# A change to a kernel

A Trainium2 kernel in raw Bass. Each change is traced through the code before it is run; then its result is given, and at the end why.

## The inputs

From the reference program:

~~~python
D_MODEL = 1024
BATCH = 1
SEQ = 512
DEPTH = 1
DEC_BATCH = 8
DEC_SEQ = 1
PAST_LEN = 2048
PAGE_SIZE = 128
MLA_HEADS = 8
MLA_NOPE = 64
MLA_ROPE = 32
MLA_V = 64
MLA_Q_RANK = 384
MLA_KV_RANK = 256
MLA_ROW = MLA_KV_RANK + MLA_ROPE
DSA_HEADS = 8
DSA_KV_HEADS = 2
DSA_HEAD_DIM = 64
DSA_GROUP = DSA_HEADS // DSA_KV_HEADS
IDX_HEADS = 8
IDX_DIM = 64
TOPK_MAX = 256
D_MIX = MLA_HEADS * MLA_V + DSA_HEADS * DSA_HEAD_DIM
N_BUCKETS = 32
MAX_DISTANCE = 128
ROPE_THETA = 10000.0
D_FF = ((8 * D_MODEL + 3 * 256 - 1) // (3 * 256)) * 256
Q_BLOCK = 128
EPS = 1e-6
IN_SPLITS = (MLA_Q_RANK, MLA_KV_RANK, MLA_ROPE,
             DSA_HEADS * DSA_HEAD_DIM, DSA_KV_HEADS * DSA_HEAD_DIM, DSA_KV_HEADS * DSA_HEAD_DIM,
             IDX_HEADS * IDX_DIM, IDX_DIM, IDX_HEADS)
D_IN = sum(IN_SPLITS)
MLA_SCALE = (MLA_NOPE + MLA_ROPE) ** -0.5
DSA_SCALE = DSA_HEAD_DIM ** -0.5
IDX_SCALE = (IDX_DIM * IDX_HEADS) ** -0.5
kernel_name = 'hymba_mla_dsa_adaln_decode_step'
~~~

The reference program's inputs, by name, type and shape:

~~~text
x_prompt: float32 [1, 512, 1024]
x_sample: float32 [8, 1, 1024]
c_prompt: float32 [1, 1024]
c_sample: float32 [8, 1024]
cache_mla: float32 [1, 160, 128, 288]
cache_kv: float32 [1, 160, 128, 2, 2, 64]
cache_idx: float32 [1, 160, 128, 64]
page_table: int32 [8, 16]
rel_bias: float32 [32, 8]
w_ada: float32 [1, 1024, 6144]
b_ada: float32 [1, 6144]
g_norm_mix: float32 [1, 1024]
g_norm_ffn: float32 [1, 1024]
w_in: float32 [1, 1024, 2024]
g_q_lat: float32 [1, 384]
w_uq: float32 [1, 384, 8, 96]
g_kv_lat: float32 [1, 256]
w_ukv: float32 [1, 256, 8, 128]
g_mla_q_nope: float32 [1, 64]
g_mla_q_rope: float32 [1, 32]
g_mla_k_nope: float32 [1, 64]
g_mla_k_rope: float32 [1, 32]
g_dsa_q: float32 [1, 64]
g_dsa_k: float32 [1, 64]
g_out: float32 [1, 1024]
w_out: float32 [1, 1024, 1024]
w_ffn_in: float32 [1, 1024, 5632]
w_ffn_out: float32 [1, 2816, 1024]
~~~

## The kernel

This version passes the check below. Parts that the changes do not touch are left out, as marked.

~~~python
from contextlib import ExitStack
import numpy as np
import concourse.bass as bass
from concourse import mybir
F32 = mybir.dt.float32
F32R = mybir.dt.float32r
I32 = mybir.dt.int32
ALU = mybir.AluOpType
ACT = mybir.ActivationFunctionType
AXX = mybir.AxisListType.X
RMAX = bass.bass_isa.ReduceOp.max
RADD = bass.bass_isa.ReduceOp.add
D, SEQ, NB, PAST, PAGE = 1024, 512, 8, 2048, 128
NPG = PAST // PAGE
H, NOPE, ROPE, VD = 8, 64, 32, 64
QK = NOPE + ROPE
QR, KVR = 384, 256
ROW = KVR + ROPE
HD, IDX = 64, 64
TOPK_P, TOPK_S = min(256, SEQ // 4), min(256, (PAST + 1) // 4)
# ... lines 21 to 23 left out
T = SEQ + NB
HT = T // 2
KD = D // 128
KF = DFF // 128
MLA_SCALE = float(QK) ** -0.5
DSA_SCALE = float(HD) ** -0.5
IDX_SCALE = float(IDX * 8) ** -0.5
NEG = -1e30
TAKEN = -3e38
C_KV, C_KR, C_Q, C_K, C_V, C_QI, C_KI, C_WI = 384, 640, 672, 1184, 1312, 1440, 1952, 2016
G_MIX, G_FFN, G_OUT, G_QL, G_KVL, G_Q, G_KN, G_KR, G_DQ, G_DK, N_GAIN = 0, 8, 16, 24, 27, 29, 30, 30, 31, 32, 33
# ... lines 35 to 63 left out
    near = bucket(255 - np.arange(384))
    far = bucket(PAST - np.arange(PAST + 1))
    onehot = (np.concatenate([near, far])[None, :] == np.arange(NBUCK)[:, None]).astype(f)
    cext = np.zeros((128, 512), f)
# ... lines 68 to 89 left out
def build(nc, a, o):
    U = units()
    stack = ExitStack()
    with stack as ctx:
        place = {}
        def sb(name, shape, dt=F32):
            place[name] = (nc.sbuf_base + 31) // 32 * 32
            return ctx.enter_context(nc.sbuf_tensor(name, shape, dt))
# ... lines 98 to 100 left out
        def sem(name):
            if name not in sems:
                sems[name] = ctx.enter_context(nc.semaphore(name))
            return sems[name]
# ... lines 105 to 107 left out
        r1 = sb("r1", [128, 8320])
        qiz = sb("qiz", [128, 8, T])
        wring = sb("wring", [128, 5632])
        latT = sb("latT", [128, 2, T])
        kT = sb("kT", [128, T])
        vT = sb("vT", [128, T])
# ... lines 114 to 116 left out
        msk = sb("msk", [128, 1152])
# ... lines 118 to 122 left out
        gT = sb("gT", [128, N_GAIN + 48])
        epsc = sb("epsc", [128, 1])
        cext = sb("cext", [128, 512])
        wtok = sb("wtok", [128, 5, 8])
        psA = ctx.enter_context(nc.psum_tensor("psA", [128, 2, 2, 512], F32))
        psV = ctx.enter_context(nc.psum_tensor("psV", [128, 2, 2, 512], F32))
        ident, flip, ones = mats[:, 0, :], mats[:, 1, :], mats[:, 2, :]
        block64, block96, rot96 = mats[:, 3, :], mats[0:QK, 4, 0:QK], mats[0:QK, 5, 0:QK]
        qcat, kcat, qz = wide[:, 0:8, :], wide[:, 8:16, :], wide[:, 16:24, :]
# ... lines 132 to 139 left out
        sqx = r1[:, 0:KD * T].rearrange("p (k t) -> p k t", k=KD)
        sq = r1[:, 0:4 * T].rearrange("p (k t) -> p k t", k=4)
        raw = r1[:, 4 * T:6 * T].rearrange("p (k t) -> p k t", k=2)
        sd = r1[:, 8 * T:10 * T].rearrange("p (k t) -> p k t", k=2)
# ... lines 144 to 148 left out
        grow = r1[:, 7824:7856]
        hsq = [wring[:, x * 768:(x + 1) * 768] for x in range(2)]
# ... lines 151 to 157 stand in the diff
        A_SS = nA; nA += 1
# ... lines 159 to 170 left out
        IQ = [(qt, h) for qt in range(1, 4) for h in range(H)]
        STEP = [("q", t) for t in range(5)] + [("k", t) for t in range(4)]
        V_H = nV; nV += len(STEP)
        A_IQ, A_B = [], []
# ... lines 175 to 180 left out
        V_BIAS = nV; nV += 3
# ... lines 182 to 190 left out
        AT = [(g, qt, h) for g in range(2) for qt in range(4) for h in range(H)]
        A_PT, V_S = nA, nV
# ... lines 193 to 196 left out
        A_KD, V_SD = nA, nV
        nA += 4 * NB; nV += 2
# ... lines 199 to 205 stand in the diff
        nA += PADA; nV += PADV
        A_G, V_U = nA, nV
# ... lines 208 to 213 left out
        sS = r1[:, 3072:4608].rearrange("p (s n) -> p s n", s=3)
        sP = r1[:, 4608:6144].rearrange("p (s n) -> p s n", s=3)
# ... lines 216 to 221 stand in the diff
        by_sample = lambda x: wring[:, x * 136:(x + 1) * 136].rearrange("p (b s) -> p b s", b=NB)
        sct, key_i, key_hi, key_lo, above, equal, before = (by_sample(x) for x in range(7))
        as_int = lambda w: w.bitcast(I32)
        thr, cand, step_up, counts, room = (wring[:, 952 + 8 * x:960 + 8 * x] for x in range(5))
# ... lines 226 to 231 stand in the diff
        w1 = r1[:, 7168:8320]
# ... lines 233 to 237 left out
        small = sb("small", [128, 64])
# ... lines 239 to 246 left out
        ukT = hflat[0:64, 0:2048].rearrange("p (k n) -> p k n", k=2)
# ... lines 248 to 253 stand in the diff
        kx = [psV[:, x, :, 0:260] for x in range(2)]
        lps = [psA[:, x, 0, :] for x in range(2)]
        krps, ropeps, latp = psA[:, 0, 1, :], psA[:, 1, 1, 0:128], psA[:, 1, 1, 0:256]
        sq2 = [wring[:, 3072 + x * 512:3584 + x * 512] for x in range(2)]
        krow, krT, ropeS = wflat[:, 11264:11776], wring[:, 4096:4608], wring[:, 4608:4736]
        heads = lambda w: w.rearrange("p (h d) -> p h d", h=H)
# ... lines 260 to 276 left out
        odT = wflat[:, 10752:10816].rearrange("p (b h) -> p b h", b=NB)
# ... lines 278 to 283 stand in the diff
        yt = hT[:].rearrange("p a t -> p (a t)")[:, 0:2048].rearrange("p (s n) -> p s n", s=2)
# ... lines 285 to 312 left out
        sa = lambda n: psA[:, n % 2]
        sv = lambda n: psV[:, n % 2]
# ... lines 315 to 337 stand in the diff
        lat_turned, lat_high, lat_split, kx_full, kx_squared, kx_dotted, page_sums, ss_ready = (sem(x) for x in (
# ... lines 339 to 352 stand in the diff
        down_w = [sem(f"down_w{s}") for s in range(4)]
        down_used, w_high, w_split, x_high, x_split, a_high, a_split = (sem(x) for x in ("down_used", "w_high", "w_split", "x_high", "x_split", "a_high", "a_split"))
        h_squared, h_summed, h_root, h_ready, tab_loaded, gback_set = (sem(x) for x in ("h_squared", "h_summed", "h_root", "h_ready", "tab_loaded", "gback_set"))
# ... lines 356 to 462 left out
        def sp_tail(sp):
            wo = a["w_out"][0].rearrange("(k p) n -> p k n", p=128)
            wf = a["w_ffn_in"][0].rearrange("(k p) n -> p k n", p=128)
# ... lines 466 to 472 stand in the diff
            load(3, wo, 3 * 128)
# ... lines 474 to 511 left out
        def pe_program(pe):
# ... lines 513 to 752 left out
            for u in range(-1, NA + 2):
# ... lines 754 to 759 left out
                if u % 2 == 1 and 0 < u < NA:
                    pe.wait_ge(cnt_ready, u // 2 + 1)
                    pe.matmul(totals[:, 0:8], ones, counts, start=True, stop=True, skip_group_check=True).then_inc(cnt_total, 1)
                if 1 <= u <= NA:
# ... lines 764 to 782 stand in the diff
            pe.matmul(totals[:, 8:16], ones, ends[:, 0:8], start=True, stop=True, skip_group_check=True)
            pe.matmul(totals[:, 16:24], earlier, ends[:, 8:16], start=True, stop=True, skip_group_check=True).then_inc(cnt_total, 1)
            pe_decode(pe)
            pe_tail(pe)
        def pe_decode(pe):
# ... lines 788 to 815 left out
            def rope_turn(b):
# ... lines 817 to 822 stand in the diff
            def rope_product(b):
                pe.wait_ge(kr_taken, b + 1)
                if b >= 2:
                    pe.wait_ge(lat_out, b - 1)
                for c in range(4):
                    mm = pe.matmul(ropeps[:, c * 32:(c + 1) * 32], krT[:, c * 128:(c + 1) * 128], qrope[:, b, :], start=True, stop=True,
                                   skip_group_check=True)
                mm.then_inc(rope_full, 1)
            def weigh(b):
                pe.wait_ge(pm_ready, b + 1)
                pe.wait_ge(rope_taken, min(b + 2, NB))
                for j in range(NPG + 1):
                    rows = pgs[:, b % 2, j, 0:KVR] if j < NPG else tok[:, 4, 0:KVR]
# ... lines 836 to 845 stand in the diff
                b, j = divmod(m, NPG)
# ... lines 847 to 851 left out
                if j == 3:
# ... lines 853 to 858 stand in the diff
            pe.wait_ge(lat_out, NB)
            for k in range(2):
                for b in range(NB):
                    c = k * 64 + b * 8
                    mm = pe.matmul(sa(n)[:, 0, c:c + 8], olb[:, b, k * 128:(k + 1) * 128], sel[:, 64:72], start=True, stop=True,
                                   skip_group_check=True)
# ... lines 865 to 867 left out
            for h in range(H):
                for k in range(2):
                    mm = pe.matmul(sv(V_OV)[(h % 2) * 64:(h % 2) * 64 + 64, 0, (h // 2) * 8:(h // 2) * 8 + 8],
                                   wukv[:, k, h * 128 + 64:(h + 1) * 128], olT[:, k, :].rearrange("p (b h) -> p h b", b=NB)[:, h, :],
                                   start=(k == 0), stop=(k == 1), skip_group_check=True)
# ... lines 873 to 879 stand in the diff
# ... lines 880 to 919 left out
            for t in range(NB):
# ... lines 921 to 927 left out
                pe.matmul(psV[0:8, par, 1, 0:128], ptb[0:NB, par, NPG, :], tok[0:NB, 4, 416:544], start=False, stop=True,
                          skip_group_check=True).then_inc(d_pv, 1)
# ... lines 930 to 932 left out
            for b in range(NB):
# ... lines 934 to 947 stand in the diff
# ... lines 948 to 962 left out
# ... lines 963 to 969 stand in the diff
# ... lines 970 to 1010 left out
        def act_program(act):
# ... lines 1012 to 1121 left out
            def put_back(x):
                what, t = STEP[x]
# ... lines 1124 to 1130 stand in the diff
                if x < len(STEP):
# ... lines 1132 to 1155 left out
            A(ssnew[:], ssnew[:], ACT.Sqrt, scale=1.0 / NOPE, bias=epsc[0:NB]).then_inc(ssn_root, 1)
            act.wait_ge(idx_acc, len(IQ))
# ... lines 1158 to 1163 stand in the diff
                    g, qt, h = AT[u]
                    W = (qt + 1) * 128
# ... lines 1166 to 1184 stand in the diff
            A = nc.scalar.activation
# ... lines 1186 to 1214 left out
            def exps(b):
                act.wait_ge(shifted, b + 1)
                A(pm[b % 2], pm[b % 2], ACT.Exp, scale=MLA_SCALE).then_inc(p_exp, 1)
# ... lines 1218 to 1225 stand in the diff
            for m in range(G):
                b, j = divmod(m, NPG)
# ... lines 1228 to 1230 left out
                if j == 1:
# ... lines 1232 to 1237 stand in the diff
                        if b + 1 < NB:
# ... lines 1239 to 1254 left out
            for x in range(3):
                act.wait_ge(a_full, A_PD + x + 1)
                dst, rows = (ptd[:, x * 8:x * 8 + 8, :].rearrange("p j r -> p (j r)"), 128) if x < 2 else (ptd[0:NB, 16, :], NB)
                A(dst, sa(A_PD + x)[0:rows, 0, 0:(512 if x < 2 else 64)], ACT.Identity).then_inc(a_free, 1)
            for t, b in enumerate(V_ORDER):
                act.wait_ge(d_pv, t + 1)
                A(od[:, b, :], psV[0:8, t % 2, 1, 0:128], ACT.Identity).then_inc(d_out, 1)
            act.wait_ge(a_full, A_OD + 1)
# ... lines 1263 to 1275 stand in the diff
            act.wait_ge(a_full, A_SS2 + 1)
            A(halves(sd[:, 0, :]), sa(A_SS2)[:, :, 0:HT], ACT.Sqrt, scale=1.0 / D, bias=epsc[:]).then_inc(a_free, 1)
# ... lines 1278 to 1294 left out
        def dve_program(v):
# ... lines 1296 to 1311 left out
            def win_low(n):
# ... lines 1313 to 1320 stand in the diff
                    ada_bias(c - 1)
# ... lines 1322 to 1434 left out
            v.wait_ge(idx_acc, len(IQ))
# ... lines 1436 to 1443 stand in the diff
                v.tensor_copy(toep[:, j * 1024:(j + 1) * 1024], sv(n).rearrange("p b n -> p (b n)")).then_inc(v_free, 1)
# ... lines 1445 to 1457 left out
            for p0, c in ((0, 0), (64, 8)):
                for odd in range(2):
                    v.tensor_copy(w1v[p0:p0 + 64, :, c + odd:c + 8:2],
                                  qiz[odd * 64:odd * 64 + 64, odd:8:2, SEQ:T].rearrange("p h b -> p b h")).then_inc(w1_ready, 1)
# ... lines 1462 to 1467 stand in the diff
            v.wait_ge(v_full, V_WC + 1)
# ... lines 1469 to 1492 left out
            v.wait_ge(a_free, A_AQ + 1)
# ... lines 1494 to 1499 stand in the diff
            v.tensor_scalar(small[:, 41:42], small[:, 8:9], 0.0, None, ALU.mult).then_inc(irel_ready, 1)
            v.wait_ge(v_full, V_ISW + 1)
            v.tensor_copy(sct[:, :, 0:NPG].rearrange("p b (x two) -> p x b two", two=2),
# ... lines 1503 to 1516 stand in the diff
                link(v.tensor_scalar(as_int(key_i), as_int(sct), 31, -2 ** 31, ALU.arith_shift_right, ALU.bitwise_or))
                link(v.tensor_tensor(as_int(key_i), as_int(sct), as_int(key_i), ALU.bitwise_xor))
                link(v.tensor_scalar(as_int(above), as_int(key_i), 16, 0xFFFF, ALU.arith_shift_right, ALU.bitwise_and))
# ... lines 1520 to 1526 stand in the diff
                    link(v.tensor_scalar(cand, thr, bit, None, ALU.add))
                    link(v.tensor_tensor(above, keys, over(cand), ALU.is_ge))
                    v.tensor_reduce(counts, above, AXX, ALU.add).then_inc(cnt_ready, 1)
                    yield
                    v.wait_ge(cnt_total, k + 1)
                    link(v.tensor_scalar(step_up, totals[:, 0:8], TOPK_S - 0.5, bit, ALU.is_gt, ALU.mult))
                    link(v.tensor_tensor(thr, thr, step_up, ALU.add))
                    if k == 15:
                        link(v.tensor_tensor(above, key_hi, over(thr), ALU.is_gt))
                        link(v.tensor_tensor(equal, key_hi, over(thr), ALU.is_equal))
                        link(v.scalar_tensor_tensor(key_lo, key_lo, 1.0, equal, ALU.add, ALU.mult))
                        link(v.scalar_tensor_tensor(key_lo, above, 65537.0, key_lo, ALU.mult, ALU.add))
                        link(v.tensor_scalar(key_lo, key_lo, -1.0, None, ALU.add))
                        link(v.memset(thr, 0.0))
                    yield
                link(v.tensor_tensor(above, key_lo, over(thr), ALU.is_gt))
                link(v.tensor_tensor(equal, key_lo, over(thr), ALU.is_equal))
                v.tensor_reduce(ends[:, 0:8], above, AXX, ALU.add)
                v.tensor_reduce(ends[:, 8:16], equal, AXX, ALU.add).then_inc(cnt_ready, 1)
                v.wait_ge(cnt_total, STEPS + 1)
                link(v.tensor_copy(room, totals[:, 8:16]))
                v.tensor_tensor(room, room, totals[:, 16:24], ALU.add).then_inc(totals_read, 1)
                v.wait_ge(totals_read, 1)
                link(v.memset(before[:, :, 0:1], 0.0))
                for s in range(NPG):
                    link(v.tensor_tensor(before[:, :, s + 1:s + 2], before[:, :, s:s + 1], equal[:, :, s:s + 1], ALU.add))
                link(v.tensor_scalar(room, room, -1.0, float(TOPK_S), ALU.mult, ALU.add))
                link(v.tensor_tensor(before, before, over(room), ALU.is_lt))
# ... lines 1555 to 1594 stand in the diff
            dve_tail(v, link)
        def dve_decode(v, link):
# ... lines 1597 to 1621 left out
            def shift(b):
                v.wait_ge(gmax, b + 1)
                v.tensor_tensor(pm[b % 2], sfull[b % 2], hstat[:, 1, :].unsqueeze(1).broadcast_to([128, NPG + 1, 8]), ALU.subtract).then_inc(shifted, 1)
# ... lines 1625 to 1635 stand in the diff
                ins = v.memset(sfull[x][:, NPG, :], NEG)
            ins.then_inc(neg_set, 1)
            low_part(0)
            for m in range(G):
# ... lines 1640 to 1646 left out
                if b >= 1:
# ... lines 1648 to 1653 stand in the diff
            v.tensor_copy(mixT[:, 0:4, SEQ:T], sv(V_OV)[:, 0, 0:32].rearrange("p (k b) -> p k b", k=4)).then_inc(v_free, 1)
# ... lines 1655 to 1664 left out
            for x in range(2):
                n = V_SD + x
                v.wait_ge(v_full, n + 1)
# ... lines 1668 to 1681 stand in the diff
            link(v.reciprocal(small[0:64, 12:13], small[0:64, 10:11]))
# ... lines 1683 to 1701 left out
        def split_input(v, n, k):
            v.tensor_copy(xhigh[:, k:k + 4, :], hT[:, k:k + 4, :]).then_inc(x_high, 1)
# ... lines 1704 to 1716 stand in the diff
# ... lines 1717 to 1786 left out
        def pool_program(g):
# ... lines 1788 to 1808 left out
            for b in range(NB):
                if b >= 2:
                    g.wait_ge(a_full, A_IP + 2 * b - 2)
# ... lines 1812 to 1823 stand in the diff
# ... lines 1824 to 1832 left out
            for b in range(NB):
# ... lines 1834 to 1837 left out
# ... lines 1838 to 1843 stand in the diff
            g.wait_ge(lat_pv, NB)
# ... lines 1845 to 1881 left out
~~~

## The check

Each version is built for the chip and then run in the instruction-level simulator with its race detector on. The run must end, and the outputs must be finite and agree with the reference within bounds. A version can fail by a data race, a semaphore race, a deadlock, NaN or inf, wrong values, a read of memory that it has not written, or a refusal by the build. The simulator fills memory that was never written with NaN and refuses most reads of bytes that still belong to an earlier tile.

## Change 1, to the kernel above

~~~diff
--- before.py
+++ after.py
@@ -151,7 +151,7 @@
         htm = [wring[:, 1536 + x * 768:2304 + x * 768] for x in range(3)]
         hss = [wring[:, 3840 + x * 16:3856 + x * 16] for x in range(2)]
         hrt = wring[:, 3872:4128].rearrange("p (h d) -> p h d", h=H)
-        gback = sb("gback", [128, 2])
+        gback = sb("gback", [128, 3])
         halves = lambda ap: ap.rearrange("p (h t) -> p h t", h=2)
         nA = 0
         A_XT = [nA + i for i in range(7)]; nA += 7
@@ -199,7 +199,7 @@
         V_SN = nV; nV += 1
         A_PD = nA; nA += 3
         A_OD = nA; nA += 1
-        A_MIX = nA; nA += 2
+        A_MIX = nA; nA += 1
         V_OUT = nV; nV += 8
         A_SS2 = nA; nA += 1
         PADA, PADV = nA % 2, nV % 2
@@ -216,6 +216,10 @@
         sPT = r1[:, 6144:7680].rearrange("p (s n) -> p s n", s=3)
         ohn, g8, rbias = r1[0:32, 3072:3456], r1[0:8, 3456:3840], r1[0:32, 3840:3848]
         stat = sb("stat", [128, 3, 4])
+        lsum = [vT[:, x * 8:x * 8 + 8] for x in range(2)]
+        rsum, ss8 = vT[:, 16:24], vT[:, 24:32]
+        dump = r1[:, 0:512]
+        comb = [wring[:, 4098 + x * 512:4610 + x * 512] for x in range(2)]
         gated = sb("gated", [128, 2, 8])
         top8 = sb("top8", [128, 8])
         trev, toep = wring[:, 0:2048], wring[:, 2050:4098]
@@ -226,6 +230,7 @@
         ends = wring[:, 992:1008]
         earlier = wring[:, 1008:1136]
         totals = psA[:, 0, 1, :]
+        ptot = [wring[:, 1136 + x * 8:1144 + x * 8] for x in range(2)]
         ip = r1[:, 3848:5896].rearrange("p (s n) -> p s n", s=2)
         kiT = r1[:, 0:1024].rearrange("p (s n) -> p s n", s=2)
         irel = r1[:, 6144:7168]
@@ -248,6 +253,7 @@
         aqraw = hflat[:, 2048:2176]
         ssnew = sb("ssnew", [NB, 8])
         qflat = qiz[:].rearrange("p a t -> p (a t)")
+        otm = [qflat[:, x * 512:(x + 1) * 512] for x in range(8)]
         bm64, s64, ohf = r1[0:64, 0:2049], r1[0:64, 2049:4098], r1[0:32, 2049:4098]
         qs8 = r1[0:NB, 3072:3840]
         pgs = wflat[:, 0:9216].rearrange("p (s j n) -> p s j n", s=2, j=NPG)
@@ -278,6 +284,8 @@
         mask_rows = nc.dram_tensor("mask_rows", [NB, PAST + 1], F32, kind="Internal").ap()
         toepv = toep.rearrange("p (h n) -> p h n", h=H)
         mixT = hT
+        sqs = r1[:, 0:64].rearrange("p (k b) -> p k b", k=8)
+        rms8 = r1[:, 64:80].rearrange("p (g b) -> p g b", g=2)
         bias_rows = nc.dram_tensor("bias_rows", [8, 384], F32, kind="Internal").ap()
         MQ = {1: (0, 256), 2: (256, 640), 3: (640, 1152)}
         actT = wide[:, 0:KF, :]
@@ -315,23 +323,23 @@
         a_full, a_free, v_full, v_free = sem("a_full"), sem("a_free"), sem("v_full"), sem("v_free")
         in_loaded, const_loaded, wres_loaded = sem("in_loaded"), sem("const_loaded"), sem("wres_loaded")
         gain_loaded, sel_loaded = sem("gain_loaded"), sem("sel_loaded")
-        ada_full, ada_part, ada_sum, ada_done, c_zeroed, ada_first = (sem(x) for x in ("ada_full", "ada_part", "ada_sum", "ada_done", "c_zeroed", "ada_first"))
+        ada_full, ada_part, ada_sum, ada_done, c_zeroed = (sem(x) for x in ("ada_full", "ada_part", "ada_sum", "ada_done", "c_zeroed"))
         ada_w = [sem(f"ada_w{s}") for s in range(8)]
         ada_at = [wring[:, 0:2048], wring[:, 2048:4096], wflat[:, 0:2048], wflat[:, 2048:4096], r1[:, 5200:7248],
                   wukv[:].rearrange("p k n -> p (k n)"), wflat[:, 5720:7768], tok[:].rearrange("p a n -> p (a n)")[:, 0:2048]]
         aslot = lambda c: ada_at[c if c < 8 else 6 + c % 2].rearrange("p (k n) -> p k n", k=KD)
         win_w = [sem(f"win_w{s}") for s in range(4)]
-        c_silu, eps_set, amod_done, hT_scaled, hT_done = sem("c_silu"), sem("eps_set"), sem("amod_done"), sem("hT_scaled"), sem("hT_done")
-        zeroed, norm_done, rope_done, dve_chain, act_chain = sem("zeroed"), sem("norm_done"), sem("rope_done"), sem("dve_chain"), sem("act_chain")
+        c_silu, eps_set, hT_scaled, hT_done = sem("c_silu"), sem("eps_set"), sem("hT_scaled"), sem("hT_done")
+        zeroed, norm_done, rope_done, dve_chain = sem("zeroed"), sem("norm_done"), sem("rope_done"), sem("dve_chain")
         kr_spread, tokens_stored = sem("kr_spread"), sem("tokens_stored")
         sq_written = sem("sq_written")
-        idx_acc, bias_loaded, bias_out, trev_loaded, toep_done = sem("idx_acc"), sem("bias_loaded"), sem("bias_out"), sem("trev_loaded"), sem("toep_done")
-        mask_done, stats_ready, exp_done, p_ready, pv_done, o_free = (sem(x) for x in ("mask_done", "stats_ready", "exp_done", "p_ready", "pv_done", "o_free"))
-        mixed, sq2_written, x_new, h2_scaled, h2_done = (sem(x) for x in ("mixed", "sq2_written", "x_new", "h2_scaled", "h2_done"))
+        idx_acc, bias_loaded, bias_out, trev_loaded = sem("idx_acc"), sem("bias_loaded"), sem("bias_out"), sem("trev_loaded")
+        stats_ready, exp_done, pv_done, o_free = (sem(x) for x in ("stats_ready", "exp_done", "pv_done", "o_free"))
+        sq2_written, x_new, h2_scaled, h2_done = (sem(x) for x in ("sq2_written", "x_new", "h2_scaled", "h2_done"))
         y_stored = [sem(f"y_stored{s}") for s in range(2)]
         ptab_loaded, qs_gained, w1_ready, irel_ready, wz_ready, pn_ready = (sem(x) for x in (
             "ptab_loaded", "qs_gained", "w1_ready", "irel_ready", "wz_ready", "pn_ready"))
-        far_loaded, mask_out, mask_back, top_done, bm_ready = (sem(x) for x in ("far_loaded", "mask_out", "mask_back", "top_done", "bm_ready"))
+        far_loaded, mask_out, mask_back, top_done = (sem(x) for x in ("far_loaded", "mask_out", "mask_back", "top_done"))
         idx_pages = [sem(f"idx_pages{x}") for x in range(2)]
         mla_pages = [sem(f"mla_pages{x}") for x in range(2)]
         kv_rows = [sem(f"kv_rows{x}") for x in range(3)]
@@ -339,14 +347,18 @@
             "lat_turned", "lat_high", "lat_split", "kx_full", "kx_squared", "kx_dotted", "page_sums", "ss_ready"))
         kr_packed, kr_turned, kr_taken, rope_full, rope_taken, rope_read = (sem(x) for x in (
             "kr_packed", "kr_turned", "kr_taken", "rope_full", "rope_taken", "rope_read"))
-        aq_rounded, aq_done, qrope_zero, qrope_done, tab_high, tab_done, tab_q, ssn_ready, ssn_root = (sem(x) for x in (
-            "aq_rounded", "aq_done", "qrope_zero", "qrope_done", "tab_high", "tab_done", "tab_q", "ssn_ready", "ssn_root"))
+        aq_done, qrope_zero, qrope_done, tab_high, tab_done, tab_q, ssn_ready, ssn_root = (sem(x) for x in (
+            "aq_done", "qrope_zero", "qrope_done", "tab_high", "tab_done", "tab_q", "ssn_ready", "ssn_root"))
         smax, gmax, shifted, p_exp, psum_ready, gsum, pm_ready = (sem(x) for x in ("smax", "gmax", "shifted", "p_exp", "psum_ready", "gsum", "pm_ready"))
         lat_pv, lat_out, s64_ready, p64_exp, p64_ready, ptb_ready, d_pv, d_out = (sem(x) for x in (
             "lat_pv", "lat_out", "s64_ready", "p64_exp", "p64_ready", "ptb_ready", "d_pv", "d_out"))
         rows_ready = sem("rows_ready")
         new_score, new_in, cnt_ready, cnt_total = (sem(x) for x in ("new_score", "new_in", "cnt_ready", "cnt_total"))
         totals_read = sem("totals_read")
+        mask_cut, comb_ready, o_squared = (sem(x) for x in (
+            "mask_cut", "comb_ready", "o_squared"))
+        mix_root, mix_rec, mix_scaled, mix_turned, mix_taken, l_free = (sem(x) for x in (
+            "mix_root", "mix_rec", "mix_scaled", "mix_turned", "mix_taken", "l_free"))
         STEPS = 32
         mix_s, neg_set, new_sums = sem("mix_s"), sem("neg_set"), sem("new_sums")
         tail_w = [sem(f"tail_w{s}") for s in range(4)]
@@ -466,7 +478,7 @@
             wd = a["w_ffn_out"][0].rearrange("(k p) n -> p k n", p=128)
             def load(s, src, col):
                 sp.dma_start(pieces(wraw[s]), src[:, :, bass.ds(col, 128)]).then_inc(tail_w[s], 16)
-            sp.wait_ge(p_ready, len(AT))
+            sp.wait_ge(lat_pv, NB)
             for s in range(3):
                 load(s, wo, s * 128)
             sp.wait_ge(v_full, V_SD + 2)
@@ -764,19 +776,19 @@
                     g, qt, h = AT[u - 1]
                     n = A_PT + u - 1
                     pe.wait_ge(a_free, n - 1)
-                    pe.wait_ge(p_ready, u)
+                    pe.wait_ge(exp_done, u)
                     for kt in range(qt + 1):
                         mm = pe.transpose(sa(n)[:, 0, kt * 128:(kt + 1) * 128], sP[:, (u - 1) % 3, kt * 128:(kt + 1) * 128], ident)
                     mm.then_inc(a_full, 1)
                 if u >= 2:
                     g, qt, h = AT[u - 2]
-                    pair, p0 = (u - 2) // 2, (h % 2) * 64
+                    group = (u - 2) // 8
                     pe.wait_ge(a_free, A_PT + u - 1)
-                    if pair >= 2 and h % 2 == 0:
-                        pe.wait_ge(o_free, pair - 1)
+                    if group >= 2 and h == 0:
+                        pe.wait_ge(o_free, group - 1)
                     for kt in range(qt + 1):
                         vv = vm[:, kt, h * 64:(h + 1) * 64] if g == 0 else tok[:, kt, 416 + (h // 4) * 64:480 + (h // 4) * 64]
-                        mm = pe.matmul(psV[p0:p0 + 64, pair % 2, 1, 0:128], vv, sPT[:, (u - 2) % 3, kt * 128:(kt + 1) * 128],
+                        mm = pe.matmul(psV[:, group % 2, 1, h * 64:(h + 1) * 64], sPT[:, (u - 2) % 3, kt * 128:(kt + 1) * 128], vv,
                                        start=(kt == 0), stop=(kt == qt), skip_group_check=True)
                     mm.then_inc(pv_done, 1)
             pe.wait_ge(cnt_ready, STEPS + 1)
@@ -817,6 +829,7 @@
                 pe.wait_ge(kr_packed, b + 1)
                 if b >= 1:
                     pe.wait_ge(kr_taken, b)
+                    pe.wait_ge(mix_taken, min(2 * b, 8))
                 for c in range(4):
                     mm = pe.transpose(krps[:, c * 128:(c + 1) * 128], krow[:, c * 128:(c + 1) * 128], ident)
                 mm.then_inc(kr_turned, 1)
@@ -836,10 +849,18 @@
                     q = 32 * (j % 4)
                     mm = pe.matmul(latp[q:q + 32], pm32[b % 2][:, j, :], rows, start=(j < 4), stop=(j > NPG - 4), skip_group_check=True)
                 mm.then_inc(lat_pv, 1)
+            def mix_turn(x, b):
+                pe.wait_ge(mix_scaled, x + 1)
+                pe.wait_ge(kr_taken, b + 1)
+                if x >= 1:
+                    pe.wait_ge(mix_taken, x)
+                for c in range(4):
+                    mm = pe.transpose(krps[:, c * 128:(c + 1) * 128], otm[x][:, c * 128:(c + 1) * 128], ident)
+                mm.then_inc(mix_turned, 1)
             pe.wait_ge(totals_read, 1)
             pe.wait_ge(a_free, A_PT + len(AT))
             pe.wait_ge(v_free, V_S + len(AT))
-            pe.wait_ge(o_free, len(AT) // 2)
+            pe.wait_ge(o_free, len(AT) // 8)
             pe.wait_ge(qrope_done, 1)
             turn(0)
             for m in range(G):
@@ -853,6 +874,8 @@
                     rope_product(b)
                 if j == 7 and b >= 1:
                     weigh(b - 1)
+                if b < 4 and j in (9, 13):
+                    mix_turn(2 * b + j // 13, b)
             weigh(NB - 1)
             n = A_OL
             pe.wait_ge(a_free, n - 1)
@@ -873,7 +896,7 @@
             mm.then_inc(v_full, 1)
             pe.wait_ge(far_loaded, 16)
             pe.wait_ge(pn_ready, 2)
-            pe.wait_ge(o_free, len(AT) // 2)
+            pe.wait_ge(o_free, len(AT) // 8)
             for x in range(3):
                 n = V_BF + x
                 pe.wait_ge(v_free, n - 1)
@@ -934,14 +957,13 @@
                 mm = pe.transpose(sa(n)[:, 0, b * 8:b * 8 + 8], od[:, b, :], ident[0:8, 0:8])
             mm.then_inc(a_full, 1)
         def pe_tail(pe):
+            n = A_MIX
+            pe.wait_ge(sq2_written, 1)
+            pe.wait_ge(a_free, n - 1)
             for g in range(2):
-                n = A_MIX + g
-                pe.wait_ge(sq2_written, 4 * g + 4)
-                pe.wait_ge(a_free, n - 1)
-                for hf in range(2):
-                    for k in range(4):
-                        mm = pe.matmul(sa(n)[:, hf, 0:HT], ones, sqx[:, 4 * g + k, hf * HT:(hf + 1) * HT], start=(k == 0), stop=(k == 3))
-                mm.then_inc(a_full, 1)
+                for k in range(4):
+                    mm = pe.matmul(sa(n)[:, 0, g * 8:g * 8 + 8], ones, sqs[:, 4 * g + k, :], start=(k == 0), stop=(k == 3), skip_group_check=True)
+            mm.then_inc(a_full, 1)
             def passes(low, high, src, out, k0=0, nk=KD, last=KD, need=None):
                 for k in range(nk):
                     if need is not None and k % need[1] == 0:
@@ -963,7 +985,7 @@
             out_turn(1)
             n = A_SS2
             pe.wait_ge(a_free, n - 1)
-            pe.wait_ge(sq2_written, 16)
+            pe.wait_ge(sq2_written, 9)
             for hf in range(2):
                 for k in range(KD):
                     mm = pe.matmul(sa(n)[:, hf, 0:HT], ones, sqx[:, k, hf * HT:(hf + 1) * HT], start=(k == 0), stop=(k == KD - 1))
@@ -1124,7 +1146,7 @@
                 n, w, c = A_B[x], (128 if t < 4 else NB), t * 128
                 act.wait_ge(a_full, n + 1)
                 src = sa(n).rearrange("p b (h t) -> p (b h) t", h=4)
-                dst, d, g = (qcat, QK, 0) if what == "q" else (kcat, NOPE, 1)
+                dst, d, g = (qcat, QK, 2 if t < 4 else 0) if what == "q" else (kcat, NOPE, 1)
                 A(dst[0:d, :, c:c + w], src[0:d, :, 0:w], ACT.Identity, scale=gback[0:d, g:g + 1]).then_inc(a_free, 1)
             act.wait_ge(gback_set, 1)
             for x in range(len(STEP) + 2):
@@ -1158,6 +1180,9 @@
             for n in range(16):
                 act.wait_ge(a_full, A_IP + n + 1)
                 A(kiT[:, n % 2, :], sa(A_IP + n)[:, 0, :], ACT.Identity).then_inc(a_free, 1)
+            def square_mix(x):
+                act.wait_ge(o_free, x + 1)
+                A(dump, otm[x], ACT.Square, accum_out=ss8[:, x:x + 1]).then_inc(o_squared, 1)
             NA = len(AT)
             for u in range(NA + 2):
                 if u < NA:
@@ -1166,19 +1191,19 @@
                     act.wait_ge(stats_ready, u + 1)
                     if u >= 3:
                         act.wait_ge(a_full, A_PT + u - 2)
-                    A(sP[:, u % 3, 0:W], sS[:, u % 3, 0:W], ACT.Exp, scale=(MLA_SCALE if g == 0 else 1.0),
-                      bias=stat[:, u % 3, 1:2], accum_out=stat[:, u % 3, 2:3]).then_inc(exp_done, 1)
+                    if h == 0 and u >= 16:
+                        act.wait_ge(l_free, u // 8 - 1)
+                    A(sP[:, u % 3, 0:W], sS[:, u % 3, 0:W], ACT.Exp, scale=-1.0,
+                      bias=stat[:, u % 3, 0:1], accum_out=lsum[u // 8 % 2][:, h:h + 1]).then_inc(exp_done, 1)
                 if 1 <= u <= NA:
                     n, W = A_PT + u - 1, (AT[u - 1][1] + 1) * 128
                     act.wait_ge(a_full, n + 1)
                     if u - 1 >= 3:
                         act.wait_ge(pv_done, u - 3)
                     A(sPT[:, (u - 1) % 3, 0:W], sa(n)[:, 0, 0:W], ACT.Identity).then_inc(a_free, 1)
-                if u >= 3 and u % 2 == 1:
-                    g, qt, h = AT[u - 2]
-                    pair = (u - 2) // 2
-                    act.wait_ge(pv_done, u - 1)
-                    A(mixT[:, 4 * g + h // 2, qt * 128:(qt + 1) * 128], psV[:, pair % 2, 1, 0:128], ACT.Identity).then_inc(o_free, 1)
+                if u >= 12 and u % 8 == 4:
+                    square_mix(u // 8 - 1)
+            square_mix(7)
             act_decode(act)
             act_tail(act)
         def act_decode(act):
@@ -1218,8 +1243,12 @@
             def take(b):
                 act.wait_ge(lat_pv, b + 1)
                 A(olb[:, b, :], latp, ACT.Identity).then_inc(lat_out, 1)
+            def scale_mix(x):
+                A(otm[x], otm[x], ACT.Identity, scale=ss8[:, x:x + 1]).then_inc(mix_scaled, 1)
             act.wait_ge(aq_done, 1)
             act.wait_ge(pv_done, len(AT))
+            act.wait_ge(o_squared, 8)
+            A(ss8, ss8, ACT.Sqrt, scale=1.0 / 512, bias=epsc[:]).then_inc(mix_root, 1)
             query_columns(0)
             query_columns(1)
             rounded_up(0)
@@ -1232,6 +1261,10 @@
                     take_rope(b)
                 if j == 3:
                     take_rope_scores(b)
+                if b < 4 and j in (5, 9):
+                    if b == 0 and j == 5:
+                        act.wait_ge(mix_rec, 1)
+                    scale_mix(2 * b + j // 9)
                 if b >= 1:
                     if j == 0:
                         roots(b - 1)
@@ -1263,13 +1296,10 @@
             A(odT.rearrange("p b h -> p (b h)"), sa(A_OD)[:, 0, 0:64], ACT.Identity).then_inc(a_free, 1)
         def act_tail(act):
             A = nc.scalar.activation
-            act.wait_ge(o_free, len(AT) // 2)
             act.wait_ge(mix_s, 1)
-            for k in range(KD):
-                A(sqx[:, k, :], mixT[:, k, :], ACT.Square).then_inc(sq2_written, 1)
-            for g in range(2):
-                act.wait_ge(a_full, A_MIX + g + 1)
-                A(halves(sd[:, g, :]), sa(A_MIX + g)[:, :, 0:HT], ACT.Sqrt, scale=1.0 / 512, bias=epsc[:]).then_inc(a_free, 1)
+            A(sqs, mixT[:, :, SEQ:T], ACT.Square).then_inc(sq2_written, 1)
+            act.wait_ge(a_full, A_MIX + 1)
+            A(rms8, sa(A_MIX)[:, 0, 0:16].rearrange("p (g b) -> p g b", g=2), ACT.Sqrt, scale=1.0 / 512, bias=epsc[:]).then_inc(a_free, 1)
             act.wait_ge(x_new, 8)
             for k in range(KD):
                 A(sqx[:, k, :], xT[:, k, :], ACT.Square).then_inc(sq2_written, 1)
@@ -1313,8 +1343,11 @@
                 v.wait_ge(in_high, n + 1)
                 v.tensor_tensor(winlow[n % 4], winraw[n % 4], winhigh[n % 2].bitcast(F32), ALU.subtract).then_inc(in_split, 1)
             v.wait_ge(a_free, A_XT[6] + 1)
-            v.tensor_copy(gback[0:64, 0:1], gT[0:64, G_Q:G_Q + 1])
-            v.tensor_copy(gback[0:64, 1:2], gT[0:64, G_KN:G_KN + 1]).then_inc(gback_set, 1)
+            v.tensor_copy(gback[0:64, 1:2], gT[0:64, G_KN:G_KN + 1])
+            link(v.tensor_copy(gback[0:64, 0:1], gT[0:64, G_Q:G_Q + 1]))
+            v.tensor_scalar(gT[:, G_DQ:G_DQ + 1], gT[:, G_DQ:G_DQ + 1], -DSA_SCALE, None, ALU.mult)
+            v.tensor_scalar(gback[:, 2:3], gback[:, 0:1], -MLA_SCALE, None, ALU.mult).then_inc(gback_set, 1)
+            v.wait_ge(gback_set, 1)
             for c in range(8):
                 ada_sums(c)
                 if c >= 1:
@@ -1436,8 +1469,23 @@
             for qt in range(1, 4):
                 m1 = MQ[qt][1]
                 link(v.tensor_tensor(msk[:, m1 - 128:m1], msk[:, m1 - 128:m1], cext[:, 384:512], ALU.add))
+            link(v.tensor_scalar(cext[:], cext[:], -1.0, None, ALU.mult))
+            def top_rounds():
+                for qt in range(1, 4):
+                    m0, m1 = MQ[qt]
+                    for r in range(TOPK_P // 8):
+                        link(v.max(top8[:], msk[:, m0:m1]))
+                        link(v.match_replace(msk[:, m0:m1], top8[:], msk[:, m0:m1], TAKEN))
+                        yield
+                    v.tensor_scalar(msk[:, m0:m1], msk[:, m0:m1], TAKEN / 2, -NEG, ALU.is_gt, ALU.mult).then_inc(mask_cut, 1)
+            rounds = top_rounds()
+            def some_rounds(n):
+                for _ in range(n):
+                    next(rounds, None)
+            some_rounds(3)
             v.wait_ge(v_full, V_BIAS + 1)
-            v.tensor_copy(g8, sv(V_BIAS)[0:8, 0, 0:384]).then_inc(v_free, 1)
+            v.tensor_scalar(g8, sv(V_BIAS)[0:8, 0, 0:384], -1.0, None, ALU.mult).then_inc(v_free, 1)
+            some_rounds(6)
             for j in range(2):
                 n = V_BIAS + 1 + j
                 v.wait_ge(v_full, n + 1)
@@ -1462,6 +1510,7 @@
             link(v.tensor_copy(qd[:].rearrange("p (b h) -> p b h", b=NB), qz[:, :, SEQ:T].rearrange("p h b -> p b h")))
             link(v.memset(qdz[:], 0.0))
             v.tensor_copy(qdz[:].rearrange("p (b x) -> p b x", x=72)[:, :, 0:8], qd[:].rearrange("p (b h) -> p b h", b=NB)).then_inc(w1_ready, 1)
+            some_rounds(5)
             v.wait_ge(v_full, V_KN + 1)
             v.tensor_copy(knew, sv(V_KN)[0:NB, 0, :]).then_inc(v_free, 1)
             v.wait_ge(const_loaded, 64)
@@ -1494,6 +1543,7 @@
             v.tensor_tensor(aq[:, 1], aqraw, aq[:, 0].bitcast(F32), ALU.subtract).then_inc(aq_done, 1)
             link(v.tensor_copy(rb64[:].rearrange("p (b h) -> p b h", b=NB), rbias.unsqueeze(1).broadcast_to([NBUCK, NB, 8])))
             v.tensor_scalar(small[:, 40:41], small[:, 8:9], 0.0, None, ALU.mult).then_inc(pn_ready, 1)
+            some_rounds(12)
             v.wait_ge(v_full, V_IS + 1)
             v.tensor_scalar(irel, sv(V_IS).rearrange("p b n -> p (b n)"), 0.0, None, ALU.max).then_inc(v_free, 1)
             v.wait_ge(v_free, V_IS + 1)
@@ -1503,14 +1553,6 @@
                           sv(V_ISW)[:, 0, 0:128].rearrange("p (x b two) -> p x b two", x=8, two=2)).then_inc(v_free, 1)
             v.wait_ge(v_free, V_ISW + 1)
             v.wait_ge(new_in, 16)
-            def top_rounds():
-                for qt in range(1, 4):
-                    m0, m1 = MQ[qt]
-                    for r in range(TOPK_P // 8):
-                        link(v.max(top8[:], msk[:, m0:m1]))
-                        link(v.match_replace(msk[:, m0:m1], top8[:], msk[:, m0:m1], TAKEN))
-                        yield
-                    link(v.tensor_scalar(msk[:, m0:m1], msk[:, m0:m1], TAKEN / 2, NEG, ALU.is_gt, ALU.mult))
             over = lambda w: w.unsqueeze(2).broadcast_to([128, NB, NPG + 1])
             def search():
                 link(v.tensor_scalar(sct, sct, 0.0, None, ALU.add))
@@ -1520,7 +1562,7 @@
                 link(v.tensor_scalar(as_int(equal), as_int(key_i), 0xFFFF, None, ALU.bitwise_and))
                 link(v.tensor_copy(key_hi, as_int(above)))
                 link(v.tensor_copy(key_lo, as_int(equal)))
-                link(v.tensor_scalar(earlier, cext[:, 384:512], -1.0, None, ALU.is_lt))
+                link(v.tensor_scalar(earlier, cext[:, 384:512], 1.0, None, ALU.is_gt))
                 link(v.memset(thr, 0.0))
                 for k in range(STEPS):
                     keys, bit = (key_hi, key_lo)[k // 16], float(2 ** (15 - k % 16))
@@ -1555,40 +1597,33 @@
                 link(v.tensor_tensor(before, before, equal, ALU.mult))
                 link(v.tensor_tensor(before, before, above, ALU.add))
                 v.tensor_scalar(sct, before, 0.5, NEG, ALU.is_lt, ALU.mult).then_inc(top_done, 1)
-            rounds, steps = top_rounds(), search()
+            steps = search()
+            def take_group(x):
+                v.wait_ge(exp_done, 8 * x + 8)
+                v.reciprocal(rsum, lsum[x % 2]).then_inc(l_free, 1)
+                v.wait_ge(l_free, x + 1)
+                v.wait_ge(pv_done, 8 * x + 8)
+                v.tensor_tensor(heads(otm[x]), heads(psV[:, x % 2, 1, :]), rsum.unsqueeze(2).broadcast_to([128, H, 64]), ALU.mult).then_inc(o_free, 1)
             NA = len(AT)
-            for u in range(NA + 1):
-                if u < NA:
-                    g, qt, h = AT[u]
-                    n, W, c = V_S + u, (qt + 1) * 128, u % 3
-                    S = sS[:, c, 0:W]
-                    v.wait_ge(v_full, n + 1)
-                    if u >= 3:
-                        v.wait_ge(exp_done, u - 2)
-                    if g == 0:
-                        v.tensor_tensor_reduce(S, sv(n)[:, 0, 0:W], cext[:, 512 - W:512], 1.0, TAKEN, ALU.add, ALU.max,
-                                               stat[:, c, 0:1]).then_inc(v_free, 1)
-                        v.wait_ge(v_free, n + 1)
-                        v.tensor_scalar(stat[:, c, 1:2], stat[:, c, 0:1], -MLA_SCALE, None, ALU.mult).then_inc(stats_ready, 1)
-                    else:
-                        near = min(W, 256)
-                        if W > near:
-                            link(v.tensor_scalar(S[:, 0:W - near], sv(n)[:, 0, 0:W - near], DSA_SCALE, toepv[:, h, 0:1], ALU.mult, ALU.add))
-                        v.scalar_tensor_tensor(S[:, W - near:W], sv(n)[:, 0, W - near:W], DSA_SCALE, toepv[:, h, 256 - near:256],
-                                               ALU.mult, ALU.add).then_inc(v_free, 1)
-                        v.wait_ge(v_free, n + 1)
-                        mask = cext[:, 384:512] if qt == 0 else msk[:, MQ[qt][0]:MQ[qt][1]]
-                        link(v.tensor_tensor_reduce(S, S, mask, 1.0, TAKEN, ALU.add, ALU.max, stat[:, c, 0:1]))
-                        v.tensor_scalar(stat[:, c, 1:2], stat[:, c, 0:1], -1.0, None, ALU.mult).then_inc(stats_ready, 1)
-                if u >= 1:
-                    c, W = (u - 1) % 3, (AT[u - 1][1] + 1) * 128
-                    v.wait_ge(exp_done, u)
-                    link(v.reciprocal(stat[:, c, 3:4], stat[:, c, 2:3]))
-                    v.tensor_scalar(sP[:, c, 0:W], sP[:, c, 0:W], stat[:, c, 3:4], None, ALU.mult).then_inc(p_ready, 1)
-                for _ in range(2 if u % 2 or u == 0 else 1):
-                    next(rounds, None)
-                if u < NA:
-                    next(steps)
+            for u in range(NA):
+                g, qt, h = AT[u]
+                n, W, c = V_S + u, (qt + 1) * 128, u % 3
+                v.wait_ge(v_full, n + 1)
+                if u >= 3:
+                    v.wait_ge(exp_done, u - 2)
+                if g == 0:
+                    bias = cext[:, 512 - W:512]
+                else:
+                    v.wait_ge(comb_ready, u - NA // 2 + 1)
+                    bias = comb[u % 2][:, 0:W]
+                v.tensor_tensor_reduce(sS[:, c, 0:W], sv(n)[:, 0, 0:W], bias, 1.0, -TAKEN, ALU.add, ALU.min, stat[:, c, 0:1]).then_inc(v_free, 1)
+                v.wait_ge(v_free, n + 1)
+                v.tensor_scalar(stat[:, c, 1:2], stat[:, c, 0:1], 1.0, None, ALU.mult).then_inc(stats_ready, 1)
+                next(rounds, None)
+                if u >= 8 and u % 8 == 3:
+                    take_group(u // 8 - 1)
+                next(steps)
+            take_group(7)
             for _ in steps:
                 pass
             dve_decode(v, link)
@@ -1625,11 +1660,18 @@
             def row_sums(b):
                 v.wait_ge(p_exp, b + 1)
                 v.tensor_reduce(hstat[:, 2, :], pm[b % 2].rearrange("p j h -> p h j"), AXX, ALU.add).then_inc(psum_ready, 1)
+            def mix_take(x):
+                g, qt = divmod(x, 4)
+                v.wait_ge(mix_turned, x + 1)
+                v.tensor_tensor(mixT[:, 4 * g:4 * g + 4, qt * 128:(qt + 1) * 128], krps.rearrange("p (k n) -> p k n", k=4),
+                                gT[:, G_OUT + 4 * g:G_OUT + 4 * g + 4].unsqueeze(2).broadcast_to([128, 4, 128]), ALU.mult).then_inc(mix_taken, 1)
             def normalise(b):
                 v.wait_ge(gsum, b + 1)
                 link(v.reciprocal(hstat[:, 3, :], hstat[:, 3, :]))
                 v.tensor_tensor(pm[b % 2], pm[b % 2], hstat[:, 3, :].unsqueeze(1).broadcast_to([128, NPG + 1, 8]), ALU.mult).then_inc(pm_ready, 1)
             v.wait_ge(pv_done, len(AT))
+            v.wait_ge(mix_root, 1)
+            v.reciprocal(ss8, ss8).then_inc(mix_rec, 1)
             table(0)
             for x in range(2):
                 v.memset(pm32[x][:, :, 8:32], 0.0)
@@ -1648,6 +1690,8 @@
                     for at_j, step in ((1, scores), (3, shift), (4, row_sums), (5, normalise)):
                         if j == at_j:
                             step(b - 1)
+                if b < 4 and j in (10, 14):
+                    mix_take(2 * b + j // 14)
             for step in (scores, shift, row_sums, normalise):
                 step(NB - 1)
             v.wait_ge(v_full, V_OV + 1)
@@ -1668,14 +1712,14 @@
                 for g in range(2):
                     c4 = 2 * x + g
                     ins = v.scalar_tensor_tensor(s64[:, c4 * 512:(c4 + 1) * 512].rearrange("r (j p) -> r j p", j=4),
-                                                 sv(n)[0:64, g, :].rearrange("r (j p) -> r j p", j=4), DSA_SCALE,
+                                                 sv(n)[0:64, g, :].rearrange("r (j p) -> r j p", j=4), -1.0,
                                                  by_slot[:, 4 * c4:4 * c4 + 4, :], ALU.mult, ALU.add)
                 ins.then_inc(v_free, 1)
             v.wait_ge(v_full, V_SN + 1)
             v.tensor_tensor_reduce(small[0:64, 0:8], sv(V_SN)[0:64, 0, 0:8], sel[0:64, 72:80], 1.0, 0.0, ALU.mult, ALU.add,
                                    small[0:64, 8:9]).then_inc(v_free, 1)
             v.wait_ge(v_free, V_SN + 1)
-            link(v.scalar_tensor_tensor(s64[:, PAST:PAST + 1], small[0:64, 8:9], DSA_SCALE, bm64[:, PAST:PAST + 1], ALU.mult, ALU.add))
+            link(v.scalar_tensor_tensor(s64[:, PAST:PAST + 1], small[0:64, 8:9], -1.0, bm64[:, PAST:PAST + 1], ALU.mult, ALU.add))
             link(v.tensor_reduce(small[0:64, 11:12], s64, AXX, ALU.max))
             v.tensor_scalar(small[0:64, 9:10], small[0:64, 11:12], -1.0, None, ALU.mult).then_inc(s64_ready, 1)
             v.wait_ge(p64_exp, 1)
@@ -1704,13 +1748,13 @@
             v.wait_ge(x_high, n + 1)
             v.tensor_tensor(xlow[:, k:k + 4, :], hT[:, k:k + 4, :], xhigh[:, k:k + 4, :].bitcast(F32), ALU.subtract).then_inc(x_split, 1)
         def dve_tail(v, link):
+            v.wait_ge(a_free, A_MIX + 1)
+            link(v.reciprocal(rms8, rms8))
+            hs = mixT[:, :, SEQ:T]
+            link(v.tensor_tensor(hs.rearrange("p (g k) b -> p g k b", g=2), hs.rearrange("p (g k) b -> p g k b", g=2),
+                                 rms8.unsqueeze(2).broadcast_to([128, 2, 4, NB]), ALU.mult))
+            link(v.tensor_tensor(hs, hs, gT[:, G_OUT:G_OUT + 8].unsqueeze(2).broadcast_to([128, 8, NB]), ALU.mult))
             for g in range(2):
-                v.wait_ge(a_free, A_MIX + g + 1)
-                link(v.reciprocal(sd[:, g, :], sd[:, g, :]))
-                for k in range(4 * g, 4 * g + 4):
-                    v.scalar_tensor_tensor(mixT[:, k, :], mixT[:, k, :], gT[:, G_OUT + k:G_OUT + k + 1], sd[:, g, :],
-                                           ALU.mult, ALU.mult).then_inc(mixed, 1)
-                v.wait_ge(mixed, 4 * g + 4)
                 split_input(v, g, 4 * g)
             def add_gated(slot, m, gate, count, s):
                 x = xT[:, bass.ds(m, 1), :].rearrange("p a t -> p (a t)")
@@ -1812,12 +1856,25 @@
                 fetch(ip[:, b % 2, :], "cache_idx", IDX, b, idx_pages[b % 2])
             mla_rows = lambda b: fetch(pgs[:, b % 2].rearrange("p j n -> p (j n)"), "cache_mla", ROW, b, mla_pages[b % 2])
             kv_rows_of = lambda b, s: fetch(kvp[s].rearrange("p j n -> p (j n)"), "cache_kv", 256, b, kv_rows[s])
-            g.wait_ge(v_full, V_S + len(AT) // 2)
+            def combine(x):
+                _, qt, h = AT[len(AT) // 2 + x]
+                W = (qt + 1) * 128
+                near = min(W, 256)
+                c = comb[x % 2]
+                if h == 0 and qt >= 1:
+                    g.wait_ge(mask_cut, qt)
+                if x >= 2:
+                    g.wait_ge(stats_ready, len(AT) // 2 + x - 1)
+                mask = cext[:, 384:512] if qt == 0 else msk[:, MQ[qt][0]:MQ[qt][1]]
+                if W > near:
+                    g.tensor_scalar(c[:, 0:W - near], mask[:, 0:W - near], toepv[:, h, 0:1], None, ALU.add)
+                g.tensor_tensor(c[:, W - near:W], mask[:, W - near:W], toepv[:, h, 256 - near:256], ALU.add).then_inc(comb_ready, 1)
+            g.wait_ge(v_full, V_S + len(AT) // 2 + 1)
             mla_rows(0)
+            for x in range(len(AT) // 2):
+                combine(x)
             g.wait_ge(v_full, V_S + len(AT))
             mla_rows(1)
-            g.wait_ge(pv_done, len(AT))
-            kv_rows_of(0, 0)
             def head_max(b):
                 g.wait_ge(smax, b + 1)
                 g.partition_all_reduce(hstat[:, 1, :], hstat[:, 0, :], 128, RMAX).then_inc(gmax, 1)
@@ -1838,6 +1895,9 @@
                 if 1 <= b + 1 < NB - 1:
                     g.wait_ge(lat_pv, b + 1)
                     mla_rows(b + 2)
+                if b == 4:
+                    g.wait_ge(mix_turned, 8)
+                    kv_rows_of(0, 0)
                 if b == NB - 2:
                     g.wait_ge(lat_pv, b + 1)
                     kv_rows_of(1, 1)
~~~

### Trace

**Step 1. Hunks in order.**
- `gback` grows to 3 columns; `A_MIX` takes one tile.
- New views: `lsum`, `rsum`, `ss8` in `vT` 0:32; `dump` r1 0:512; `comb` wring 4098:5122; `ptot`; `otm` qflat 0:4096; `sqs`, `rms8` r1 0:80.
- Semaphores are dropped and added.
- SP tail waits `lat_pv`. PE attention writes query-major output to `psV[:, group % 2, 1, h*64...]`; `mix_turn` uses `krps`. `sqs` sums replace `sqx` sums.
- ACT: `gback` column 2 for t < 4, `square_mix`, Exp scale -1, `scale_mix`, short tail.
- DVE: negated gains, `cext`, `g8`; early top-k rounds; `take_group`, `mix_take`, `-1.0` decode factors, `rms8` tail.
- Pool: `combine`; `kv_rows_of(0, 0)` moved to b == 4.

**Step 2. Signs.** Prompt MLA queries carry -MLA_SCALE; `cext` is multiplied by -1. DSA queries carry -DSA_SCALE through gT, `g8` negates the bias, and the mask cut writes +1e30 or 0. Each score s is thus a negated logit. The reduce uses initial 3e38 and `min`, so stat column 0 is minus the maximum logit. `Exp(-s + stat)` gives exp(logit - max). Decode MLA keeps column 0 for t = 4 with `scale=MLA_SCALE`. Decode DSA reads `qz[:, :, SEQ:T]`, negated and scaled, and both uses multiply by -1.0. `rb64` comes from `rbias`, not from `g8`. `earlier` changes to `is_gt` 1.0, which matches the negated `cext`.

**Step 3. Is gback fully written?** Rows 0:64 are copied. Rows 64:96 of column 0 were already read by the q put-back, so they have an unseen writer. The new `gback[:, 0:1]` read also covers 96:128. The writer's extent is in left-out lines, so no fault can be shown. The column 0 copy is linked before the multiply; ACT waits on `gback_set`.

**Step 4. Top-k rounds.** TOPK_P is 128, so 16 rounds per qt. Calls before attention are 3+6+5+12 = 26. Cuts fall on calls 17, 33 and 49: before attention, u = 6, and u = 22. DVE needs DSA bias only from u = 32. Pool's waits on `mask_cut` 1, 2, 3 are therefore reachable.

**Step 5. Combine ring.** Pool x = 0 and 1 fill slots 0 and 1. For x = 2 it waits `stats_ready` 33, which means score 32 has read slot 0. Last, x = 31 waits 62, meaning score 61 has read slot 1. DVE at u = 63 waits `comb_ready` 32. Toep is ordered before Pool by `v_full` V_S+33, since PE reuses slots only after DVE frees them. Toep ends at 4098, exactly where comb begins. All operands are SBUF. With W = 512, the two pieces cover 0:256 and 256:512; the increment sits on the second, and each Pool core handles its own partitions in order. `krT` and `sq2` overlap comb and toep, but PE decode starts after `v_free` V_S+64, after the final comb read and therefore after Pool's toep reads.

**Step 6. Attention groups.** Head 0 writes columns 0:64 and head 7 writes 448:512. Each head's `start` clears the bank's written bits but not data, as the Trainium skill's PSUM page states; earlier heads are complete, so their sums stay. Scores use bank index 0, outputs index 1. `take_group(0)` runs at u = 11 after `exp_done` 8 and `pv_done` 8. PE group 2 waits `o_free` 1; group 7 waits 6. ACT at u = 16 waits `l_free` 1 and at u = 56 waits 6, protecting the two `lsum` slots.

**Step 7. Can DVE and PE lock?** At DVE u = 11, `pv_done` 8 comes from PE trip 9. That trip wants `cnt_ready` 5; DVE has given 6 by u = 10. At the end `take_group(7)` wants `pv_done` 64 from PE trip 65, which has no count wait because 65 exceeds NA. Trip 63 wants `cnt_ready` 32, given at u = 62. ACT squares group 0 at u = 12 and group 6 at u = 60, with group 7 after the loop. No cycle appears.

**Step 8. otm and kvp.** w1v copies have read qiz on DVE before `otm` is written. `square_mix` waits `o_free`; root, reciprocal and scale pass through `o_squared`, `mix_root` and `mix_rec`. The moved KV fetch waits `mix_turned` 8, so PE has read every `otm` if the page buffer lies over qflat.

**Step 9. dump.** ACT's last square writes r1 0:512 after `o_free` 8. `bm64` is r1[0:64, 0:2049]. After `take_group(7)`, DVE finishes the search and increments `top_done` without waiting on `o_squared`. Could the returning mask DMA hit `bm64` while ACT writes `dump`? The destination and waits of that DMA are in left-out lines. If it waits only on the mask chain, it races. This remains open. Earlier, `kiT` is safe: DVE passed `V_IS` before `o_free` 1.

**Step 10. krps mixing.** For b = 0: ACT scales x = 0 at j = 5 and x = 1 at 9; PE turns at 9 and 13; DVE takes at 10 and 14. `mix_turn(1)` wants `mix_taken` 1. For b = 3 the values are x = 6 and 7. `rope_turn(1)` wants `mix_taken` 2 and from b = 4 on 8. This orders `krps` reuse, provided `rope_turn(b)` is called in block b; its call is left out. ACT's block at b = 0 wants `mix_rec`, given before DVE's loop. Otm column h*64+d becomes block h//2, matching mixT, and x = 4g+qt matches `divmod(x, 4)`.

**Step 11. vT.** `lsum`, `rsum` and `ss8` occupy disjoint 8-column ranges. PV reads values from `vm` and `tok`; printed lines show no later read of `vT`.

**Step 12. Tail.** `sq2_written` is 1 for `sqs`, then 9 after eight `sqx` writes. `A_MIX` columns 0:8 and 8:16 form sequential groups. `rms8` is consumed before DVE produces `x_new`, so `sqx` may overwrite it. Prompt mixT columns are written by `mix_take`, earlier on DVE; decode columns are normalised by links before `split_input`. SP's `lat_pv` wait does not depend on tail weights. `PADA` restores parity.

**Step 13. Weighing.** No printed line yields a certain failure. The riskiest new access is ACT's `dump` write beside a possible early `bm64` load, then the full-height `gback` read. Neither has a printed conflicting line. The new `psV` accumulation is closed by `o_free`, and the new `krps` use by `mix_taken`. The forecast is a pass, with a data race as the main alternative.

Verdict before the run: it passes the check (chance of passing: 68 in 100).

### Result

The version passed the check.

## Why change 1 passed

A near version deadlocked:

~~~text
DeadlockException: Deadlock detected!
simulate(): machine quiescent with 25 timeline(s) still parked — deadlock:
  The program has branches, so an instruction said to be still to come may never run.
  Core 0: ACT is stuck at I-7774 (Activation, kernel.py:1196): l_free (Sem220) is 0 and must be >= 1. Nothing found on this core adds to it.
  Core 0: DVE is stuck at I-9839 (EventSemaphore, just before kernel.py:1620): v_full (Sem102) is 37 and must be >= 38. PE I-2298 (Matmult, kernel.py:771) would add 1, but comes 5 instructions after I-2291, where PE is stuck; 68 more instruc
~~~

From that version to this one:

~~~diff
--- before.py
+++ after.py
@@ -356,6 +356,6 @@
         new_score, new_in, cnt_ready, cnt_total = (sem(x) for x in ("new_score", "new_in", "cnt_ready", "cnt_total"))
         totals_read = sem("totals_read")
-        mask_cut, comb_ready, o_scaled, o_squared = (sem(x) for x in (
-            "mask_cut", "comb_ready", "o_scaled", "o_squared"))
+        mask_cut, comb_ready, o_squared = (sem(x) for x in (
+            "mask_cut", "comb_ready", "o_squared"))
         mix_root, mix_rec, mix_scaled, mix_turned, mix_taken, l_free = (sem(x) for x in (
             "mix_root", "mix_rec", "mix_scaled", "mix_turned", "mix_taken", "l_free"))
@@ -1182,5 +1182,5 @@
                 A(kiT[:, n % 2, :], sa(A_IP + n)[:, 0, :], ACT.Identity).then_inc(a_free, 1)
             def square_mix(x):
-                act.wait_ge(o_scaled, x + 1)
+                act.wait_ge(o_free, x + 1)
                 A(dump, otm[x], ACT.Square, accum_out=ss8[:, x:x + 1]).then_inc(o_squared, 1)
             NA = len(AT)
@@ -1601,9 +1601,8 @@
             def take_group(x):
                 v.wait_ge(exp_done, 8 * x + 8)
-                link(v.reciprocal(rsum, lsum[x % 2]))
+                v.reciprocal(rsum, lsum[x % 2]).then_inc(l_free, 1)
+                v.wait_ge(l_free, x + 1)
                 v.wait_ge(pv_done, 8 * x + 8)
                 v.tensor_tensor(heads(otm[x]), heads(psV[:, x % 2, 1, :]), rsum.unsqueeze(2).broadcast_to([128, H, 64]), ALU.mult).then_inc(o_free, 1)
-                v.wait_ge(o_free, x + 1)
-                v.tensor_scalar(rsum, rsum, 1.0, None, ALU.mult).then_inc(o_scaled, 1)
             NA = len(AT)
             for u in range(NA):
~~~

The easiest place to break is the two-slot `lsum` ring. From `h == 0 and u >= 16`, ACT waits `l_free` to `u // 8 - 1`: 1 at u = 16, 6 at u = 56. The only increment is in `take_group`: `v.reciprocal(rsum, lsum[x % 2]).then_inc(l_free, 1)`. `take_group(0)` runs at DVE u = 11 and needs only `exp_done` 8 and `pv_done` 8. ACT and PE reach both without any `l_free`, so the wait at u = 16 can be met. `take_group(5)` at u = 51 supplies the 6 for u = 56. `v.wait_ge(l_free, x + 1)` also orders the reciprocal before the multiply that reads `rsum`.

The near version had `link(v.reciprocal(rsum, lsum[x % 2]))` instead, with no increment of `l_free`. Its message says so: ACT is stuck because "l_free (Sem220) is 0 and must be >= 1", and "Nothing found on this core adds to it". DVE then waits for `v_full` 38 behind a PE that is itself stuck; that this follows from ACT's stop is likely, since PE's own wait is not in the message. The rule comes from the code and the message: a wait needs an increment that can be reached before it. The simulator's pass settles nothing about the chip.

The trace in hindsight. The forecast was right. Steps 6 and 7 decided it: the `l_free` waits of 1 and 6, `pv_done` 8 at PE trip 9, `cnt_ready` 6 by DVE u = 10 and 32 at u = 62 all recount correctly. Step 6 named the `l_free` waits but never quoted the increment in `take_group`, and step 7 did not carry that semaphore through its cycle check; that is the very line the near version lacked. Steps 3, 9 and 10 rested on left-out lines: the writer of the upper `gback` rows, the destination and waits of the returning mask DMA against `dump`, and the call of `rope_turn`. The passing run reported none of them as a fault in the simulator.

To carry over. When a change adds a ring guarded by a new semaphore, quote the instruction that increments it and check that this instruction is reached before the first wait, without depending on what that wait holds back.
